# A change to a kernel

A Trainium2 kernel in Tile. Each change is traced through the code before it is run; then its result is given, and at the end why.

## The inputs

From the reference program:

~~~python
D_MODEL = 1024
BATCH = 1
SEQ = 256
DEPTH = 1
DEC_BATCH = 8
DEC_SEQ = 4
PAST_LEN = 1024
PAGE_SIZE = 128
D_PLE = 256
A_GROUPS = 4
A_WIDTH = 128
A_CHUNK = 128
A_DIM = A_GROUPS * A_WIDTH
B_HEADS = 8
B_HEAD_DIM = 64
B_DIM = B_HEADS * B_HEAD_DIM
MOBA_BLOCK = 256
MOBA_TOPK = 3
Q_BLOCK = 64
D_FF = 4 * D_MODEL
IN_DIM = 2 * A_DIM + 3 * B_DIM
EPS = 1e-6
kernel_name = "hymba_gmlp_moba_decode_step"
_drawn_inputs = setup_inputs
def setup_inputs(seed: int = 0) -> dict:
    key = jax.random.key(seed)
    ks = jax.random.split(key, 24)
    n_pages = PAST_LEN // PAGE_SIZE
    n_used = DEC_BATCH * n_pages
    n_pool = n_used + (n_used + 3) // 4
    f32 = jnp.float32
    nrm = lambda k, shp, sc: jax.random.normal(k, shp, f32) * sc
    gain = lambda k, shp: 1.0 + 0.05 * jax.random.normal(k, shp, f32)
    page_table = jax.random.permutation(ks[6], n_pool)[:n_used].reshape(DEC_BATCH, n_pages).astype(jnp.int32)
    return {
        "x_prompt": nrm(ks[0], (BATCH, SEQ, D_MODEL), 1.0),
        "x_sample": nrm(ks[1], (DEC_BATCH, DEC_SEQ, D_MODEL), 1.0),
        "p_prompt": nrm(ks[2], (DEPTH, BATCH, SEQ, D_PLE), 1.0),
        "p_sample": nrm(ks[3], (DEPTH, DEC_BATCH, DEC_SEQ, D_PLE), 1.0),
        "cache_k": nrm(ks[4], (DEPTH, n_pool, PAGE_SIZE, B_HEADS, B_HEAD_DIM), 1.0),
        "cache_v": nrm(ks[5], (DEPTH, n_pool, PAGE_SIZE, B_HEADS, B_HEAD_DIM), 1.0),
        "page_table": page_table,
        "ln1": gain(ks[7], (DEPTH, D_MODEL)),
        "w_in": nrm(ks[8], (DEPTH, D_MODEL, IN_DIM), D_MODEL ** -0.5),
        "a_v_norm": gain(ks[9], (DEPTH, A_GROUPS, A_WIDTH)),
        "a_ws": nrm(ks[10], (DEPTH, A_GROUPS, A_CHUNK, A_CHUNK), A_CHUNK ** -0.5),
        "a_bs": gain(ks[11], (DEPTH, A_GROUPS, A_CHUNK)),
        "q_norm": gain(ks[12], (DEPTH, B_HEAD_DIM)),
        "k_norm": gain(ks[13], (DEPTH, B_HEAD_DIM)),
        "w_out": nrm(ks[14], (DEPTH, A_DIM + B_DIM, D_MODEL), (A_DIM + B_DIM) ** -0.5),
        "ln2": gain(ks[15], (DEPTH, D_MODEL)),
        "w_up": nrm(ks[16], (DEPTH, D_MODEL, D_FF), D_MODEL ** -0.5),
        "w_down": nrm(ks[17], (DEPTH, D_FF, D_MODEL), D_FF ** -0.5),
        "ln3": gain(ks[18], (DEPTH, D_MODEL)),
        "w_ple_gate": nrm(ks[19], (DEPTH, D_MODEL, D_MODEL), D_MODEL ** -0.5),
        "w_ple_proj": nrm(ks[20], (DEPTH, D_PLE, D_MODEL), D_PLE ** -0.5),
        "ple_norm": gain(ks[21], (DEPTH, D_MODEL)),
    }
def setup_inputs(seed=0):
    import zlib
    import numpy as np
    out = dict(_drawn_inputs(seed))
    spreads = {}
    factors = {'a_bs': 2.705, 'q_norm': 8.0, 'ln3': 8.0, 'ple_norm': 3.587}
    for name, (base, spread) in spreads.items():
        noise = np.random.default_rng([zlib.crc32(name.encode()), seed]).standard_normal(out[name].shape)
        drawn = base * np.exp(spread * noise) if base else spread * noise
        out[name] = __import__('jax').numpy.asarray(drawn.astype(out[name].dtype))
    for name, factor in factors.items():
        out[name] = (out[name] * factor).astype(out[name].dtype)
    return out
~~~

## The kernel

This version passes the check below.

~~~python
from contextlib import ExitStack
import concourse.bass as bass
import concourse.tile as tile
from concourse import mybir
from concourse._compat import with_exitstack
F32 = mybir.dt.float32
F32R = mybir.dt.float32r
I32 = mybir.dt.int32
AF = mybir.ActivationFunctionType
OP = mybir.AluOpType
AX = mybir.AxisListType
N = 288
NP = 256
NS = 32
D = 1024
EPS = 1e-6
SCALE = 0.125
NEG = -1e30
NRAW = 4
NHI = 3
NKV = 4
NTMP = 10
LEAD = 8.0
N_IN = 20
NPOOL = 80
POOL_PAGES = (1, 4, 7)
ORDER = (
    "q q m q q k k k K k v v K v v a K a a a K u u u V u G G V G G V "
    "A - V A - K K A - K A - K o V o V V V o o O O O O"
).split()
@with_exitstack
def tile_decode_step(ctx: ExitStack, tc: tile.TileContext, w, xT, pT, kT, vP, pt, vec, const, aws, abd, abs_,
                     y_o, k_o, v_o, s_o):
    nc = tc.nc
    ctx.enter_context(tc.manual_schedule())
    pe, act, dve, pool, sp = nc.tensor, nc.scalar, nc.vector, nc.gpsimd, nc.sync
    sb = ctx.enter_context(tc.tile_pool(name="sb", bufs=1))
    ps = ctx.enter_context(tc.tile_pool(name="ps", bufs=1, space=bass.MemoryType.PSUM))
    uid = [0]
    def stile(shape, tag, bufs=1, dt=F32):
        uid[0] += 1
        return sb.tile(shape, dt, name=f"{tag}_{uid[0]}", tag=tag, bufs=bufs)
    def ptile(tag, bufs):
        uid[0] += 1
        return ps.tile([128, 512], F32, name=f"{tag}_{uid[0]}", tag=tag, bufs=bufs)
    def mm_ps():
        return ptile("mm", 3)
    def misc_ps():
        return ptile("misc", 3)
    def s_ps():
        return ptile("S", 2)
    def tmp():
        return stile([128, N], "tmp", NTMP)
    pt_sb = stile([1, 64], "pt", dt=I32)
    vec_sb = stile([128, 38], "vec")
    cst = stile([128, 476], "const")
    aws_sb = stile([128, 4, 128], "aws")
    abd_sb = stile([NS, 4, NS], "abd")
    abs_sb = stile([128, 4, 128], "abs")
    ones = stile([128, 128], "ones")
    eps = stile([128, 1], "eps")
    pool.dma_start(pt_sb, pt)
    pool.dma_start(vec_sb, vec)
    dve.memset(ones, 1.0)
    dve.memset(eps, EPS)
    heps = stile([128, 1], "heps")
    dve.memset(heps, -0.5 * EPS)
    ln1 = lambda k: vec_sb[:, k:k + 1]
    ln2 = lambda k: vec_sb[:, 8 + k:9 + k]
    ln3 = lambda k: vec_sb[:, 16 + k:17 + k]
    plen = lambda k: vec_sb[:, 24 + k:25 + k]
    avn = lambda k: vec_sb[:, 32 + k:33 + k]
    qng = vec_sb[:, 36:37]
    kng = vec_sb[:, 37:38]
    ident = cst[:, 0:128]
    cmask = cst[:, 128:256]
    blk = cst[:, 256:384]
    omask = cst[:, 384:448]
    hmask = cst[:, 448:456]
    sel = cst[:, 456:472]
    iota = cst[:, 472:476]
    h = stile([128, 8, N], "h")
    e = stile([128, 8, N], "e")
    T1 = stile([128, 4 * N], "T1")
    Qbd = stile([128, 4 * N], "T6")
    pool.memset(Qbd, 0.0)
    Qb = Qbd[:, :1024].rearrange("p (j b q h) -> p j b q h", j=4, b=8, q=4, h=8)
    NW = w.shape[0]
    raw, hi, lo = {}, {}, {}
    def load_w(c, parts=1):
        if c >= NW:
            return
        raw[c] = stile([128, 1024], "raw", NRAW)
        n = 1024 // parts
        for i in range(parts):
            sp.dma_start(raw[c][:, n * i:n * i + n], w[c][:, n * i:n * i + n])
    def split_hi(c, a=0, b=1024):
        if c >= NW:
            return
        if a == 0:
            hi[c] = stile([128, 1024], "hi", NHI, F32R)
        act.activation(hi[c][:, a:b], raw[c][:, a:b], AF.Copy)
    def split_lo(c, a=0, b=1024):
        if c >= NW:
            return
        if a == 0:
            lo[c] = stile([128, 1024], "lo", NHI, F32R)
        dve.tensor_tensor(lo[c][:, a:b], raw[c][:, a:b], hi[c][:, a:b].bitcast(F32), OP.subtract)
    kvt = {}
    pace = {"pe": 0.0, "dma": 0.0, "page": 0, "used": 0}
    def load_pages(us, tile_needed=-1):
        pace["pe"] += us
        while pace["page"] < 128:
            t, i = divmod(pace["page"], 8)
            if t >= pace["used"] + NKV or (t > tile_needed and pace["dma"] >= pace["pe"] + LEAD):
                return
            if i == 0:
                kvt[t] = stile([128, 4096], "kv", NKV)
            g, kind, n = t // 8, (t // 4) % 2, t % 4
            b4, j = i // 2, i % 2
            eng = pool if i in POOL_PAGES else sp
            idx = (4 * g + b4) * 8 + 2 * n + j
            page = eng.value_load(pt_sb[0:1, idx:idx + 1], min_val=0, max_val=NPOOL - 1)
            src = (vP if kind else kT)[bass.ds(page, 1)].rearrange("o p f -> p (o f)")
            eng.dma_start(kvt[t][:, 512 * i:512 * (i + 1)], src)
            pace["page"] += 1
            pace["dma"] += 0.73
    pending = []
    def resume(gen):
        r = next(gen, None)
        if r is not None:
            pending.append([r, gen])
    def due(n):
        while True:
            q = next((q for q in pending if q[0] == n), None)
            if q is None:
                return
            pending.remove(q)
            resume(q[1])
    def step(unit=None, weights=None, us=2.95):
        if weights is not None:
            split_hi(weights + 2)
        for q in pending:
            q[0] = q[0] - 1 if q[0] else 0
            if q[0] == 0:
                q[0] = -1
        due(-1)
        if unit is not None:
            resume(unit)
        if weights is not None:
            split_lo(weights + 2)
            load_w(weights + 2 + NRAW)
            pace["dma"] += 1.46
        load_pages(us)
        due(0)
    def drain():
        while pending:
            step()
    def mm3(out, wh, wl, xh, xl, start, stop):
        pe.matmul(out, lhsT=wh, rhs=xh, start=start, stop=False)
        pe.matmul(out, lhsT=wh, rhs=xl, start=False, stop=False)
        pe.matmul(out, lhsT=wl, rhs=xh, start=False, stop=stop)
    def split(dh, dl, src, scale=None):
        if scale is None:
            act.activation(dh, src, AF.Copy)
            dve.tensor_tensor(dl, src, dh.bitcast(F32), OP.subtract)
        else:
            act.activation(dh, src, AF.Copy, scale=scale)
            dve.scalar_tensor_tensor(dl, src, scale, dh.bitcast(F32), OP.mult, OP.subtract)
    def stat(src, lhsT):
        p = misc_ps()
        pe.matmul(p[:, :N], lhsT=lhsT, rhs=src, start=True, stop=True)
        return p[:, :N]
    def rsqrt_act(ss, count):
        y, v, y2 = tmp(), tmp(), tmp()
        act.activation(y, ss, AF.Abs_reciprocal_sqrt, bias=eps, scale=1.0 / count)
        act.activation(v, ss, AF.Identity, bias=heps, scale=-0.5 / count)
        act.activation(y2, y, AF.Square)
        return y, v, y2
    def rsqrt_dve(r, y, v, y2):
        dve.tensor_tensor(v, v, y2, OP.mult)
        dve.scalar_tensor_tensor(r, v, 1.5, y, OP.add, OP.mult)
    def g_rstd(name, acc):
        t = rsqrt_act(stat(acc, ones), D)
        yield 0
        st[name] = stile([128, N], "rs", 2)
        rsqrt_dve(st[name], *t)
    st = {}
    def k8(c, A, B, p=None):
        p = mm_ps() if p is None else p
        for k in range(8):
            s = slice(128 * k, 128 * k + 128)
            mm3(p[:, :N], hi[c][:, s], lo[c][:, s], A[:, k], B[:, k], k == 0, k == 7)
        return p[:, :N]
    p_sb = stile([128, 2, N], "T5")
    sp.dma_start(p_sb, pT)
    load_w(0, 2)
    sp.dma_start(h[:, 0:4], xT[:, 0:4])
    load_w(1)
    sp.dma_start(h[:, 4:8], xT[:, 4:8])
    load_w(2, 2)
    load_w(3)
    pool.dma_start(cst, const)
    ph = T1[:, :2 * N].bitcast(F32R).rearrange("p (k n) -> p k n", k=2)
    pl = T1[:, 2 * N:].bitcast(F32R).rearrange("p (k n) -> p k n", k=2)
    split(ph, pl, p_sb)
    for i in range(2):
        split_hi(0, 512 * i, 512 * i + 512)
        split_lo(0, 512 * i, 512 * i + 512)
    load_w(4)
    Ah = stile([128, 8, N], "Ah", dt=F32R)
    Al = stile([128, 8, N], "Al", dt=F32R)
    sqx = [stile([128, 4, N], "T2"), stile([128, 4, N], "T3")]
    xacc = [tmp(), tmp()]
    def x_split(i):
        for k in range(4 * i, 4 * i + 4):
            split(Ah[:, k], Al[:, k], h[:, k], ln1(k))
    ep = []
    def u_p(c):
        for j in range(4):
            p = [mm_ps, mm_ps, s_ps, misc_ps][j]()
            ep.append(p)
            for k in range(2):
                s = slice(512 * k + 128 * j, 512 * k + 128 * j + 128)
                mm3(p[:, :N], hi[c][:, s], lo[c][:, s], ph[:, k], pl[:, k], k == 0, k == 1)
    def e_copy(a, b):
        for m in range(a, b):
            act.activation(e[:, m], ep[m][:, :N], AF.Copy)
    u_p(0)
    x_split(0)
    split_hi(1)
    split_lo(1)
    load_w(5)
    e_copy(0, 1)
    u_p(1)
    x_split(1)
    for i in range(2):
        split_hi(2, 512 * i, 512 * i + 512)
        split_lo(2, 512 * i, 512 * i + 512)
    load_w(6)
    e_copy(1, 4)
    split_hi(3)
    split_lo(3)
    load_w(7)
    e_copy(4, 8)
    def g_x():
        for i in range(2):
            act.activation(sqx[i], h[:, 4 * i:4 * i + 4], AF.Square)
        yield 0
        for i in range(2):
            dve.tensor_reduce(xacc[i], sqx[i].rearrange("p k n -> p n k"), AX.X, OP.add)
        dve.tensor_tensor(xacc[0], xacc[0], xacc[1], OP.add)
        yield 2
        yield from g_rstd("r1", xacc[0])
    resume(g_x())
    def g_embed():
        acc = stile([128, N], "eacc")
        act.activation(acc, e[:, 0], AF.Square)
        for m in range(1, 8):
            yield 1
            q = tmp()
            act.activation(q, e[:, m], AF.Square)
            dve.tensor_tensor(acc, acc, q, OP.add)
        yield 1
        t = rsqrt_act(stat(acc, ones), D)
        yield 0
        r = stile([128, N], "rs", 2)
        rsqrt_dve(r, *t)
        for m in range(8):
            yield 1
            dve.scalar_tensor_tensor(e[:, m], e[:, m], plen(m), r, OP.mult, OP.mult)
    def in_tile(c, name, tag):
        j = (c - 2) % 4
        if j == 0:
            st[name] = stile([128, 4, N], tag)
        return j, st[name][:, j]
    def u_qk(c, name, tag, g):
        p = k8(c, Ah, Al, s_ps() if c == 3 else None)
        yield {2: 3, 3: 2}.get(c, 1)
        j, dst = in_tile(c, name, tag)
        dve.tensor_tensor(dst, p, st["r1"], OP.mult)
        sq = tmp()
        act.activation(sq, dst, AF.Square)
        yield 2 if c in (4, 5) else 1
        t = rsqrt_act(stat(sq, blk), 64)
        yield 0
        r = tmp()
        rsqrt_dve(r, *t)
        dve.scalar_tensor_tensor(dst, dst, g, r, OP.mult, OP.mult)
        if name == "q":
            for hh in range(2):
                pp = slice(64 * hh, 64 * hh + 64)
                src = dst[pp, NP:N].rearrange("p (b q) -> p b q", b=8)
                if hh:
                    act.activation(Qb[pp, j, :, :, 2 * j + hh], src, AF.Copy)
                else:
                    dve.tensor_copy(Qb[pp, j, :, :, 2 * j + hh], src)
        elif j == 3:
            yield 2
            act.dma_start(k_o, st["k"])
    def nat(src, dst_p, dst_s):
        p = misc_ps()
        for c in range(2):
            pe.transpose(p[:, 128 * c:128 * c + 128], src[:, 128 * c:128 * c + 128], ident)
        pe.transpose(p[0:NS, 256:384], src[:, NP:N], ident)
        act.activation(dst_p, p[:, 0:256].rearrange("p (c f) -> p c f", c=2), AF.Copy)
        act.activation(dst_s, p[0:NS, 256:384], AF.Copy)
    vn_p = stile([128, 2, 512], "vnp")
    vn_s = stile([NS, 512], "vns")
    def u_v(c):
        p = k8(c, Ah, Al)
        yield 1
        j, dst = in_tile(c, "v", "T4")
        dve.tensor_tensor(dst, p, st["r1"], OP.mult)
        yield 1
        f = slice(128 * j, 128 * j + 128)
        nat(dst, vn_p[:, :, f], vn_s[:, f])
        if j == 3:
            act.dma_start(v_o, st["v"])
    def u_a(c):
        p = k8(c, Ah, Al)
        yield 1
        j, dst = in_tile(c, "a", "T5")
        dve.tensor_tensor(dst, p, st["r1"], OP.mult)
        act.activation(dst, dst, AF.Gelu_apprx_tanh)
        sq = stile([128, 384], "PP" if j < 2 else "PPT", 2)[:, :N]
        act.activation(sq, dst, AF.Square)
        st[f"sq{j}"] = sq
        if j < 3:
            return
        for j in range(4):
            if j % 2 == 0:
                yield 1
            t = rsqrt_act(stat(st[f"sq{j}"], ones), 128)
            r = tmp()
            rsqrt_dve(r, *t)
            dst = st["a"][:, j]
            dve.scalar_tensor_tensor(dst, dst, avn(j), r, OP.mult, OP.mult)
        for j in range(4):
            if j % 2 == 0:
                yield 1
            t = stile([128, 384], "PP" if j < 2 else "PPT", 2)
            st[f"an{j}"] = t
            nat(st["a"][:, j], t[:, :256].rearrange("p (c f) -> p c f", c=2), t[0:NS, 256:384])
        yield 1
        act.dma_start(s_o, st["a"][:, :, NP:N])
    def u_u(c):
        p = k8(c, Ah, Al)
        yield 1
        j, dst = in_tile(c, "u", "T1")
        dve.tensor_tensor(dst, p, st["r1"], OP.mult)
        act.activation(dst, dst, AF.Gelu_apprx_tanh)
    def mix():
        if "m" not in st:
            st["m"] = (stile([128, 8, N], "Ah", dt=F32R), stile([128, 8, N], "Al", dt=F32R))
        return st["m"]
    def u_g(g):
        an = st[f"an{g}"]
        p = misc_ps()
        for c in range(2):
            pe.matmul(p[:, 128 * c:128 * c + 128], lhsT=an[:, 128 * c:128 * c + 128], rhs=aws_sb[:, g, :],
                      start=True, stop=True)
        pe.matmul(p[:, NP:N], lhsT=an[0:NS, 256:384], rhs=abd_sb[:, g, :], start=True, stop=True)
        yield 1
        Mh, Ml = mix()
        t = tmp()
        dve.tensor_tensor(t[:, :NP].rearrange("p (c t) -> p c t", c=2), p[:, :NP].rearrange("p (c t) -> p c t", c=2),
                          abs_sb[:, g:g + 1, :].to_broadcast([128, 2, 128]), OP.add)
        dve.tensor_tensor(t[:, NP:].rearrange("p (b t) -> p b t", b=8), p[:, NP:N].rearrange("p (b t) -> p b t", b=8),
                          abs_sb[:, g:g + 1, 0:4].to_broadcast([128, 8, 4]), OP.add)
        dve.tensor_tensor(t, t, st["u"][:, g], OP.mult)
        act.activation(Mh[:, g], t, AF.Copy)
        yield 0
        dve.tensor_tensor(Ml[:, g], t, Mh[:, g].bitcast(F32), OP.subtract)
    def u_A(j):
        qn, kn = st["q"], st["k"]
        S = []
        for hh in range(2):
            pp = slice(64 * hh, 64 * hh + 64)
            p = misc_ps()
            S.append(p)
            tp = (64 * hh, 0)
            pe.matmul(p[:, 0:128], lhsT=qn[pp, j, 0:128], rhs=kn[pp, j, 0:128], start=True, stop=False,
                      tile_position=tp)
            pe.matmul(p[:, 0:128], lhsT=ident, rhs=cmask, start=False, stop=True)
            pe.matmul(p[:, 256:512], lhsT=qn[pp, j, 128:256], rhs=kn[pp, j, 0:256], start=True, stop=False,
                      tile_position=tp)
            pe.matmul(p[:, 384:512], lhsT=ident, rhs=cmask, start=False, stop=True)
        yield 1
        mx = stile([128, 4], "pmx", 2)
        sm = stile([128, 4], "psm", 2)
        P = [stile([128, 384], "PP", 2) for _ in range(2)]
        for hh in range(2):
            dve.tensor_reduce(mx[:, 2 * hh:2 * hh + 1], S[hh][:, 0:128], AX.X, OP.max)
            dve.tensor_reduce(mx[:, 2 * hh + 1:2 * hh + 2], S[hh][:, 256:512], AX.X, OP.max)
        dve.tensor_scalar(mx, mx, -SCALE, None, op0=OP.mult)
        for hh in range(2):
            act.activation(P[hh][:, 0:128], S[hh][:, 0:128], AF.Exp, bias=mx[:, 2 * hh:2 * hh + 1], scale=SCALE,
                           accum_out=sm[:, 2 * hh:2 * hh + 1])
            act.activation(P[hh][:, 128:384], S[hh][:, 256:512], AF.Exp, bias=mx[:, 2 * hh + 1:2 * hh + 2],
                           scale=SCALE, accum_out=sm[:, 2 * hh + 1:2 * hh + 2])
        yield 0
        dve.reciprocal(sm, sm)
        for hh in range(2):
            dve.tensor_scalar(P[hh][:, 0:128], P[hh][:, 0:128], sm[:, 2 * hh:2 * hh + 1], None, op0=OP.mult)
            dve.tensor_scalar(P[hh][:, 128:384], P[hh][:, 128:384], sm[:, 2 * hh + 1:2 * hh + 2], None, op0=OP.mult)
        yield 1
        PT = []
        for hh in range(2):
            p = misc_ps()
            for c in range(3):
                pe.transpose(p[:, 128 * c:128 * c + 128], P[hh][:, 128 * c:128 * c + 128], ident)
            PT.append(stile([128, 384], "PPT", 2))
            if hh:
                dve.tensor_copy(PT[hh], p[:, 0:384])
            else:
                act.activation(PT[hh], p[:, 0:384], AF.Copy)
        yield 1
        Mh, Ml = mix()
        p = misc_ps()
        for hh in range(2):
            f = slice(128 * j + 64 * hh, 128 * j + 64 * hh + 64)
            pp = slice(64 * hh, 64 * hh + 64)
            pe.matmul(p[pp, 0:256], lhsT=vn_p[:, 0, f], rhs=PT[hh][:, 0:256], start=True, stop=False,
                      tile_position=(0, 64 * hh))
            pe.matmul(p[pp, 128:256], lhsT=vn_p[:, 1, f], rhs=PT[hh][:, 256:384], start=False, stop=True,
                      tile_position=(0, 64 * hh))
        yield 1
        split(Mh[:, 4 + j, :NP], Ml[:, 4 + j, :NP], p[:, 0:256])
    def u_K(t):
        g, n = t // 8, t % 4
        kt = kvt[t].rearrange("p (b j c s) -> p b j c s", b=4, j=2, c=4)
        if n % 2 == 0:
            st[f"S{n // 2}"] = s_ps()
        S = st[f"S{n // 2}"]
        c0 = 256 * (n % 2)
        for j in range(4):
            for b in range(4):
                q0 = 256 * j + 128 * g + 32 * b
                pe.matmul(S[32 * b:32 * b + 32, c0:c0 + 256].rearrange("p (j s) -> p j s", j=2),
                          lhsT=Qbd[:, q0:q0 + 32], rhs=kt[:, b, :, j, :],
                          start=j == 0, stop=j == 3, tile_position=(0, 32 * b))
        if n == 3:
            po = misc_ps()
            for j in range(4):
                pe.matmul(po[:, 0:NS], lhsT=Qbd[:, 256 * j + 128 * g:256 * j + 128 * g + 128],
                          rhs=st["k"][:, j, NP:N], start=j == 0, stop=j == 3)
        pace["used"] += 1
        yield 1
        if n == 0:
            st["bs"] = stile([128, 4], "bs", 2)
            st["bm"] = stile([128, 5], "bm", 2)
            st["ow"] = stile([128, NS], "ow", 2)
        bs, bm, ow = st["bs"], st["bm"], st["ow"]
        dve.tensor_reduce(bs[:, n:n + 1], S[:, c0:c0 + 256], AX.X, OP.add)
        dve.tensor_reduce(bm[:, n:n + 1], S[:, c0:c0 + 256], AX.X, OP.max)
        if n < 3:
            return
        S0, S1 = st["S0"], st["S1"]
        dve.tensor_tensor(ow, po[:, 0:NS], omask[:, 32 * g:32 * g + 32], OP.add)
        dve.tensor_reduce(bm[:, 4:5], ow, AX.X, OP.max)
        P = stile([128, 4 * N], "T4")
        s1 = stile([128, 8], "s1", 2)
        w4 = stile([128, 4], "w4", 2)
        b5 = stile([128, 5], "b5", 2)
        dve.tensor_reduce(s1[:, 0:1], bs, AX.X, OP.min)
        dve.scalar_tensor_tensor(w4, bs, s1[:, 0:1], iota, OP.is_le, OP.mult)
        dve.tensor_reduce(s1[:, 1:2], w4, AX.X, OP.max)
        dve.tensor_scalar(b5[:, 0:4], w4, s1[:, 1:2], NEG, op0=OP.is_equal, op1=OP.mult)
        dve.memset(b5[:, 4:5], 0.0)
        dve.tensor_tensor(bm, bm, b5, OP.add)
        dve.tensor_reduce(s1[:, 2:3], bm, AX.X, OP.max)
        dve.tensor_scalar(b5, b5, s1[:, 2:3], SCALE, op0=OP.subtract, op1=OP.mult)
        sm = stile([128, 5], "sm", 2)
        for n in range(4):
            act.activation(P[:, 256 * n:256 * n + 256], (S0, S1)[n // 2][:, 256 * (n % 2):256 * (n % 2) + 256],
                           AF.Exp, bias=b5[:, n:n + 1], scale=SCALE, accum_out=sm[:, n:n + 1])
        act.activation(P[:, 1024:1056], ow, AF.Exp, bias=b5[:, 4:5], scale=SCALE, accum_out=sm[:, 4:5])
        yield 0
        rs = stile([128, 1], "rsum", 2)
        dve.tensor_reduce(rs, sm, AX.X, OP.add)
        dve.reciprocal(rs, rs)
        st[f"rs{g}"] = rs
        yield 1
        PT = stile([128, 4 * N], "PT")
        for i in range(2):
            p = misc_ps()
            for c in range(4):
                pe.transpose(p[:, 128 * c:128 * c + 128], P[:, 512 * i + 128 * c:512 * i + 128 * c + 128], ident)
            if i:
                dve.tensor_copy(PT[:, 512 * i:512 * i + 512], p)
            else:
                act.activation(PT[:, 512 * i:512 * i + 512], p, AF.Copy)
        p = misc_ps()
        pe.transpose(p[0:NS, 0:128], P[:, 1024:1056], ident)
        dve.tensor_copy(PT[0:NS, 1024:1152], p[0:NS, 0:128])
        st[f"PT{g}"] = PT
    def u_V(t):
        g, n = t // 8, t % 4
        PT, vt = st[f"PT{g}"], kvt[t]
        if n == 0:
            st["O"] = s_ps()
            for b in range(4):
                pe.matmul(st["O"][32 * b:32 * b + 32, :], lhsT=PT[0:NS, 1024 + 32 * b:1056 + 32 * b], rhs=vn_s,
                          start=True, stop=False, tile_position=(0, 32 * b))
        O = st["O"]
        for j in range(2):
            for b in range(4):
                c = 128 * (2 * n + j) + 32 * b
                v0 = 512 * (2 * b + j)
                pe.matmul(O[32 * b:32 * b + 32, :], lhsT=PT[:, c:c + 32], rhs=vt[:, v0:v0 + 512],
                          start=False, stop=n == 3 and j == 1, tile_position=(0, 32 * b))
        pace["used"] += 1
        if n < 3:
            return
        yield 1
        Om = stile([128, 4 * N], "T4")[:, :512]
        dve.scalar_tensor_tensor(Om.rearrange("p (h d) -> p h d", h=8), O.rearrange("p (h d) -> p h d", h=8),
                                 st[f"rs{g}"], hmask[:, :, None].to_broadcast([128, 8, 64]), OP.mult, OP.mult)
        yield 1
        Mh, Ml = mix()
        p = misc_ps()
        for j in range(4):
            pe.matmul(p[:, 16 * j:16 * j + 16], lhsT=Om[:, 128 * j:128 * j + 128], rhs=sel, start=True, stop=True)
        yield 1
        tk = slice(NP + 16 * g, NP + 16 * g + 16)
        split(Mh[:, 4:8, tk], Ml[:, 4:8, tk], p[:, 0:64].rearrange("p (j t) -> p j t", j=4))
    def u_out(c, half):
        Mh, Ml = mix()
        i = (c - 22) % 4
        P = []
        for jj in range(2):
            p = mm_ps()
            P.append(p)
            for k in range(4):
                s = slice(256 * k + 128 * jj, 256 * k + 128 * jj + 128)
                mm3(p[:, :N], hi[c][:, s], lo[c][:, s], Mh[:, 4 * half + k], Ml[:, 4 * half + k], k == 0, k == 3)
        yield 1
        for jj in range(2):
            m = 2 * i + jj
            dve.tensor_tensor(h[:, m], h[:, m], P[jj][:, :N], OP.add)
            if half:
                if jj == 0:
                    st[f"L{i}"] = stile([128, 4 * N], f"T{i + 1}")
                t = st[f"L{i}"].bitcast(F32R).rearrange("p (k s n) -> p k s n", k=2, s=2)
                residual(m, t[:, jj, 0], t[:, jj, 1], ln2(m), pool if 0 < m < 7 else dve)
    def residual(m, dh, dl, g, eng):
        split(dh, dl, h[:, m], g)
        if m == 0:
            st["acc"] = stile([128, N], "acc", 1)
            act.activation(st["acc"], h[:, m], AF.Square)
        else:
            q = tmp()
            act.activation(q, h[:, m], AF.Square)
            eng.tensor_tensor(st["acc"], st["acc"], q, OP.add)
    def mask_aws():
        pool.dma_start(aws_sb, aws)
        pool.dma_start(abd_sb, abd)
        pool.dma_start(abs_sb, abs_.partition_broadcast(128))
        pool.affine_select(out=aws_sb, in_=aws_sb, pattern=[[0, 4], [1, 128]], compare_op=OP.is_ge, fill=0.0, base=0,
                           channel_multiplier=-1)
        pool.affine_select(out=abd_sb, in_=abd_sb, pattern=[[0, 4], [1, NS]], compare_op=OP.is_ge, fill=0.0, base=0,
                           channel_multiplier=-1)
    wn, kn, cnt = 2, 0, {"g": 0, "A": 0}
    units = {
        "q": lambda c: u_qk(c, "q", "T2", qng), "k": lambda c: u_qk(c, "k", "T3", kng), "v": u_v, "a": u_a,
        "u": u_u, "o": lambda c: u_out(c, 0), "O": lambda c: u_out(c, 1),
    }
    for op in ORDER:
        if op in units:
            step(units[op](wn), wn)
            wn += 1
        elif op in "KV":
            load_pages(0, kn)
            step((u_K if op == "K" else u_V)(kn), us=2.1)
            kn += 1
        elif op in "GA":
            step((u_g if op == "G" else u_A)(cnt.setdefault(op, 0)), us=1.0 if op == "G" else 2.0)
            cnt[op] += 1
        elif op == "-":
            step(us=1.0)
        elif op == "m":
            mask_aws()
    hid = []
    for s in range(4):
        t = stile([128, 4096], "kv", NKV)
        hid += [t[:, 2 * N * i:2 * N * i + 2 * N] for i in range(7)]
    for nm in ("T5", "T6"):
        t = stile([128, 4 * N], nm)
        hid += [t[:, 2 * N * i:2 * N * i + 2 * N] for i in range(2)]
    hid = [t.bitcast(F32R).rearrange("p (s n) -> p s n", s=2) for t in hid]
    class Parts:
        def __init__(self, s):
            self.s = s
        def __getitem__(self, ix):
            k = ix[1]
            return st[f"L{k // 2}"].bitcast(F32R).rearrange("p (k s n) -> p k s n", k=2, s=2)[:, k % 2, self.s]
    def u_up(c, m):
        if m == 1:
            yield from ()
        p = k8(c, Parts(0), Parts(1))
        yield 2 if m == 0 else 1
        t, r = tmp(), tmp()
        dve.tensor_tensor(t, p, st["r2"], OP.mult)
        dve.scalar_tensor_tensor(r, t, 0.0, t, OP.max, OP.mult)
        act.activation(hid[m][:, 0], r, AF.Copy)
        yield 0
        dve.tensor_tensor(hid[m][:, 1], r, hid[m][:, 0].bitcast(F32), OP.subtract)
    def rstd_at(n, name):
        yield n
        yield from g_rstd(name, st["acc"])
    def u_dn(c, m, kg):
        if kg == 0:
            st["dp"] = mm_ps()
        p = st["dp"]
        for k in range(8):
            s = slice(128 * k, 128 * k + 128)
            x = hid[8 * kg + k]
            mm3(p[:, :N], hi[c][:, s], lo[c][:, s], x[:, 0], x[:, 1], kg == 0 and k == 0, kg == 3 and k == 7)
        if kg < 3:
            return
        yield 1
        dve.tensor_tensor(h[:, m], h[:, m], p[:, :N], OP.add)
        residual(m, Gh[:, m], Gl[:, m], ln3(m), dve)
    def u_gate(c, m):
        p = k8(c, Gh, Gl)
        yield 2 if m == 0 else 1
        t = tmp()
        dve.tensor_tensor(t, p, st["r3"], OP.mult)
        act.activation(t, t, AF.Sigmoid)
        dve.tensor_tensor(t, t, e[:, m], OP.mult)
        dve.tensor_tensor(h[:, m], t, h[:, m], OP.add)
        sp.dma_start(y_o[:, m], h[:, m])
    for m in range(32):
        if m == 1:
            resume(rstd_at(1, "r2"))
        step(u_up(wn, m), wn)
        wn += 1
    Gh = stile([128, 8, N], "Ah", dt=F32R)
    Gl = stile([128, 8, N], "Al", dt=F32R)
    for m in range(8):
        for kg in range(4):
            if (m, kg) == (0, 2):
                resume(g_embed())
            step(u_dn(wn, m, kg), wn)
            wn += 1
    for m in range(8):
        if m == 1:
            resume(rstd_at(1, "r3"))
        step(u_gate(wn, m), wn)
        wn += 1
    drain()
def _constants():
    import numpy as np
    c = np.zeros((128, 476), np.float32)
    i = np.arange(128)
    c[:, 0:128] = np.eye(128)
    c[:, 128:256] = np.where(i[None, :] <= i[:, None], 0.0, NEG)
    c[:, 256:384] = (i[:, None] // 64 == i[None, :] // 64)
    b4, q = i // 32, (i % 32) // 8
    for g in range(2):
        key = np.arange(32)
        ok = (key[None, :] // 4 == (4 * g + b4)[:, None]) & (key[None, :] % 4 <= q[:, None])
        c[:, 384 + 32 * g:416 + 32 * g] = np.where(ok, 0.0, NEG)
    c[:, 448:456] = (i[:, None] % 8 == np.arange(8)[None, :])
    c[:, 456:472] = (i[:, None] // 8 == np.arange(16)[None, :])
    c[:, 472:476] = np.arange(1, 5)[None, :]
    return c
def kernel(x_prompt, x_sample, p_prompt, p_sample, cache_k, cache_v, page_table,
           ln1, w_in, a_v_norm, a_ws, a_bs, q_norm, k_norm, w_out,
           ln2, w_up, w_down, ln3, w_ple_gate, w_ple_proj, ple_norm):
    import numpy as np
    import concourse.bacc as _bacc
    from concourse.bass_utils import run_bass_kernel_spmd as _run
    A = lambda a: np.asarray(a)
    x = np.concatenate([A(x_prompt).reshape(NP, D), A(x_sample).reshape(NS, D)])
    p = np.concatenate([A(p_prompt).reshape(NP, 256), A(p_sample).reshape(NS, 256)])
    feat = lambda a: a.T.reshape(-1, 128, N).transpose(1, 0, 2)
    def chunks(m, kt, nf):
        a = A(m)
        a = a.reshape(a.shape[0] // (128 * kt), kt, 128, a.shape[1] // nf, nf)
        return a.transpose(3, 0, 2, 1, 4).reshape(-1, 128, 1024)
    wi = A(w_in)[0]
    cols = [wi[:, s:s + 512] for s in (1024, 1536, 2048, 512, 0)]
    wo = A(w_out)[0]
    wall = np.concatenate(
        [chunks(A(w_ple_proj)[0], 2, 512)] + [chunks(c, 8, 128) for c in cols]
        + [chunks(wo[:512], 4, 256), chunks(wo[512:], 4, 256), chunks(A(w_up)[0], 8, 128),
           chunks(A(w_down)[0], 8, 128), chunks(A(w_ple_gate)[0], 8, 128)])
    kc = A(cache_k)[0].reshape(NPOOL, 128, 4, 2, 64).transpose(0, 3, 4, 2, 1).reshape(NPOOL, 128, 512)
    vc = A(cache_v)[0].reshape(NPOOL, 128, 512)
    c8 = lambda a: A(a).reshape(-1, 128).T
    vec = np.concatenate([c8(ln1), c8(ln2), c8(ln3), c8(ple_norm), A(a_v_norm)[0].T,
                          np.tile(A(q_norm)[0], 2)[:, None], np.tile(A(k_norm)[0], 2)[:, None]], axis=1)
    ws = A(a_ws)[0]
    aws = ws.transpose(2, 0, 1)
    abd = np.zeros((8, 4, 4, 8, 4), np.float32)
    for b in range(8):
        abd[b, :, :, b, :] = ws[:, :4, :4].transpose(2, 0, 1)
    ins = {
        "w": wall, "xT": feat(x), "pT": feat(p), "kT": kc, "vP": vc,
        "pt": A(page_table).reshape(1, 64), "vec": vec, "const": _constants(),
        "aws": aws, "abd": abd.reshape(NS, 4, NS), "abs": A(a_bs)[0],
    }
    ins = {k: np.ascontiguousarray(v) for k, v in ins.items()}
    outs = {"y_o": (128, 8, N), "k_o": (128, 4, N), "v_o": (128, 4, N), "s_o": (128, 4, NS)}
    nc = _bacc.Bacc("TRN2", target_bir_lowering=False, num_devices=1)
    args = [nc.dram_tensor(k, v.shape, mybir.dt.from_np(v.dtype), kind="ExternalInput").ap() for k, v in ins.items()]
    args += [nc.dram_tensor(k, s, F32, kind="ExternalOutput").ap() for k, s in outs.items()]
    with tile.TileContext(nc) as tc:
        tile_decode_step(tc, *args)
    r = _run(nc, [ins], core_ids=[0]).results[0]
    tok = lambda a: np.ascontiguousarray(np.asarray(a).transpose(2, 1, 0).reshape(a.shape[2], -1))
    y, k, v, s = (tok(r[n]) for n in outs)
    return (y[:NP].reshape(1, NP, D), y[NP:].reshape(8, 4, D),
            k[:NP].reshape(1, 1, NP, 8, 64), v[:NP].reshape(1, 1, NP, 8, 64),
            k[NP:].reshape(1, 8, 4, 8, 64), v[NP:].reshape(1, 8, 4, 8, 64),
            s.reshape(1, 8, 4, 4, 128))
~~~

## The check

Each version is built for the chip and then run in the instruction-level simulator with its race detector on. The run must end, and the outputs must be finite and agree with the reference within bounds. A version can fail by a data race, a semaphore race, a deadlock, NaN or inf, wrong values, a read of memory that it has not written, or a refusal by the build. The simulator fills memory that was never written with NaN and refuses most reads of bytes that still belong to an earlier tile. Tile gives a tile its slot at its first write; tiles of one tag take their slots in the order in which the code first writes them, while other ready work may be reordered; a deadlock over slots is found when the kernel is built.

## Change 1, to the kernel above

~~~diff
--- before.py
+++ after.py
@@ -25,8 +25,8 @@
 NPOOL = 80
 POOL_PAGES = (1, 4, 7)
 ORDER = (
-    "q q m q q k k k K k v v K v v a K a a a K u u u V u G G V G G V "
-    "A - V A - K K A - K A - K o V o V V V o o O O O O"
+    "q q m q q k k k K k v K v v K v K u u u V u a V a a V a V - - - G G K G G K "
+    "A K A K A A - V o V o V o V o - - O O O O"
 ).split()
 @with_exitstack
 def tile_decode_step(ctx: ExitStack, tc: tile.TileContext, w, xT, pT, kT, vP, pt, vec, const, aws, abd, abs_,
@@ -129,22 +129,21 @@
     def resume(gen):
         r = next(gen, None)
         if r is not None:
-            pending.append([r, gen])
-    def due(n):
+            pending.append([int(r), 2 if r == 0 else int(2 * r) % 2, gen])
+    def due(phase):
         while True:
-            q = next((q for q in pending if q[0] == n), None)
+            q = next((q for q in pending if q[0] == 0 and q[1] == phase), None)
             if q is None:
                 return
             pending.remove(q)
-            resume(q[1])
+            resume(q[2])
     def step(unit=None, weights=None, us=2.95):
         if weights is not None:
             split_hi(weights + 2)
         for q in pending:
-            q[0] = q[0] - 1 if q[0] else 0
-            if q[0] == 0:
-                q[0] = -1
-        due(-1)
+            q[0] = max(q[0] - 1, 0)
+        due(0)
+        due(1)
         if unit is not None:
             resume(unit)
         if weights is not None:
@@ -152,7 +151,7 @@
             load_w(weights + 2 + NRAW)
             pace["dma"] += 1.46
         load_pages(us)
-        due(0)
+        due(2)
     def drain():
         while pending:
             step()
@@ -250,7 +249,7 @@
         for i in range(2):
             dve.tensor_reduce(xacc[i], sqx[i].rearrange("p k n -> p n k"), AX.X, OP.add)
         dve.tensor_tensor(xacc[0], xacc[0], xacc[1], OP.add)
-        yield 2
+        yield 2.5
         yield from g_rstd("r1", xacc[0])
     resume(g_x())
     def g_embed():
@@ -261,7 +260,7 @@
             q = tmp()
             act.activation(q, e[:, m], AF.Square)
             dve.tensor_tensor(acc, acc, q, OP.add)
-        yield 1
+        yield 1.5
         t = rsqrt_act(stat(acc, ones), D)
         yield 0
         r = stile([128, N], "rs", 2)
@@ -281,7 +280,7 @@
         dve.tensor_tensor(dst, p, st["r1"], OP.mult)
         sq = tmp()
         act.activation(sq, dst, AF.Square)
-        yield 2 if c in (4, 5) else 1
+        yield 2.5 if c in (4, 5) else 1.5
         t = rsqrt_act(stat(sq, blk), 64)
         yield 0
         r = tmp()
@@ -312,7 +311,7 @@
         yield 1
         j, dst = in_tile(c, "v", "T4")
         dve.tensor_tensor(dst, p, st["r1"], OP.mult)
-        yield 1
+        yield 1.5
         f = slice(128 * j, 128 * j + 128)
         nat(dst, vn_p[:, :, f], vn_s[:, f])
         if j == 3:
@@ -328,17 +327,18 @@
         st[f"sq{j}"] = sq
         if j < 3:
             return
+        for i in range(2):
+            yield 1.5
+            ts = [rsqrt_act(stat(st[f"sq{j}"], ones), 128) for j in (2 * i, 2 * i + 1)]
+            yield 0
+            for j in (2 * i, 2 * i + 1):
+                r = tmp()
+                rsqrt_dve(r, *ts[j % 2])
+                dst = st["a"][:, j]
+                dve.scalar_tensor_tensor(dst, dst, avn(j), r, OP.mult, OP.mult)
         for j in range(4):
             if j % 2 == 0:
-                yield 1
-            t = rsqrt_act(stat(st[f"sq{j}"], ones), 128)
-            r = tmp()
-            rsqrt_dve(r, *t)
-            dst = st["a"][:, j]
-            dve.scalar_tensor_tensor(dst, dst, avn(j), r, OP.mult, OP.mult)
-        for j in range(4):
-            if j % 2 == 0:
-                yield 1
+                yield 1.5
             t = stile([128, 384], "PP" if j < 2 else "PPT", 2)
             st[f"an{j}"] = t
             nat(st["a"][:, j], t[:, :256].rearrange("p (c f) -> p c f", c=2), t[0:NS, 256:384])
@@ -389,7 +389,11 @@
         yield 1
         mx = stile([128, 4], "pmx", 2)
         sm = stile([128, 4], "psm", 2)
-        P = [stile([128, 384], "PP", 2) for _ in range(2)]
+        if j % 2:
+            t = stile([128, 4 * N], "T5")
+            P = [t[:, 0:384], t[:, 384:768]]
+        else:
+            P = [stile([128, 384], "PP", 2) for _ in range(2)]
         for hh in range(2):
             dve.tensor_reduce(mx[:, 2 * hh:2 * hh + 1], S[hh][:, 0:128], AX.X, OP.max)
             dve.tensor_reduce(mx[:, 2 * hh + 1:2 * hh + 2], S[hh][:, 256:512], AX.X, OP.max)
@@ -404,18 +408,21 @@
         for hh in range(2):
             dve.tensor_scalar(P[hh][:, 0:128], P[hh][:, 0:128], sm[:, 2 * hh:2 * hh + 1], None, op0=OP.mult)
             dve.tensor_scalar(P[hh][:, 128:384], P[hh][:, 128:384], sm[:, 2 * hh + 1:2 * hh + 2], None, op0=OP.mult)
-        yield 1
-        PT = []
+        yield 1.5
+        if j % 2:
+            t = stile([128, 4 * N], "T1")
+            PT = [t[:, 0:384], t[:, 384:768]]
+        else:
+            PT = [stile([128, 384], "PPT", 2) for _ in range(2)]
         for hh in range(2):
             p = misc_ps()
             for c in range(3):
                 pe.transpose(p[:, 128 * c:128 * c + 128], P[hh][:, 128 * c:128 * c + 128], ident)
-            PT.append(stile([128, 384], "PPT", 2))
             if hh:
                 dve.tensor_copy(PT[hh], p[:, 0:384])
             else:
                 act.activation(PT[hh], p[:, 0:384], AF.Copy)
-        yield 1
+        yield 1.5
         Mh, Ml = mix()
         p = misc_ps()
         for hh in range(2):
@@ -459,7 +466,7 @@
         S0, S1 = st["S0"], st["S1"]
         dve.tensor_tensor(ow, po[:, 0:NS], omask[:, 32 * g:32 * g + 32], OP.add)
         dve.tensor_reduce(bm[:, 4:5], ow, AX.X, OP.max)
-        P = stile([128, 4 * N], "T4")
+        P = stile([128, 4 * N], "T4" if g else "T5")
         s1 = stile([128, 8], "s1", 2)
         w4 = stile([128, 4], "w4", 2)
         b5 = stile([128, 5], "b5", 2)
@@ -481,7 +488,7 @@
         dve.tensor_reduce(rs, sm, AX.X, OP.add)
         dve.reciprocal(rs, rs)
         st[f"rs{g}"] = rs
-        yield 1
+        yield 2.5
         PT = stile([128, 4 * N], "PT")
         for i in range(2):
             p = misc_ps()
@@ -517,7 +524,7 @@
         Om = stile([128, 4 * N], "T4")[:, :512]
         dve.scalar_tensor_tensor(Om.rearrange("p (h d) -> p h d", h=8), O.rearrange("p (h d) -> p h d", h=8),
                                  st[f"rs{g}"], hmask[:, :, None].to_broadcast([128, 8, 64]), OP.mult, OP.mult)
-        yield 1
+        yield 1.5
         Mh, Ml = mix()
         p = misc_ps()
         for j in range(4):
@@ -607,7 +614,7 @@
         yield 0
         dve.tensor_tensor(hid[m][:, 1], r, hid[m][:, 0].bitcast(F32), OP.subtract)
     def rstd_at(n, name):
-        yield n
+        yield n + 0.5
         yield from g_rstd(name, st["acc"])
     def u_dn(c, m, kg):
         if kg == 0:
@@ -681,7 +688,7 @@
         a = a.reshape(a.shape[0] // (128 * kt), kt, 128, a.shape[1] // nf, nf)
         return a.transpose(3, 0, 2, 1, 4).reshape(-1, 128, 1024)
     wi = A(w_in)[0]
-    cols = [wi[:, s:s + 512] for s in (1024, 1536, 2048, 512, 0)]
+    cols = [wi[:, s:s + 512] for s in (1024, 1536, 2048, 0, 512)]
     wo = A(w_out)[0]
     wall = np.concatenate(
         [chunks(A(w_ple_proj)[0], 2, 512)] + [chunks(c, 8, 128) for c in cols]
~~~

### Trace

1. Diff by hunk.
- `ORDER`: new unit sequence, u before a.
- `resume`/`due`/`step`: entries become [count, phase, gen]; phases 0 and 1 run before the unit, phase 2 at the end.
- `g_x`, `g_embed`, `u_qk`, `u_v`: waits move to half steps (misc banks, tmp).
- `u_a`: statistics in two pairs, each with a `yield 0` (tmp, misc, PP, PPT).
- `u_A`: for odd j, P goes to T5 and PT to T1; even j allocates both PPT tiles first.
- `u_K`: P in T5 for g=0, T4 for g=1; `yield 2.5` before the transposes.
- `u_V`, `rstd_at`: half-step waits.
- `cols`: 0 before 512.

2. Number the steps (m takes none): 1-4 q, 5-7 k, 8 K, 9 k, 10 v, 11 K, 12-13 v, 14 K, 15 v, 16 K, 17-19 u, 20 V, 21 u, 22 a, 23 V, 24-25 a, 26 V, 27 a, 28 V, 29-31 idle, 32-33 G, 34 K, 35-36 G, 37 K, 38 A, 39 K, 40 A, 41 K, 42-43 A, 44 idle, 45 V, 46 o, 47 V, 48 o, 49 V, 50 o, 51 V, 52 o, 53-54 idle, 55-58 O. The K/V pattern is KKKK VVVV KKKK VVVV, which matches `(t // 4) % 2`. There are 28 weight units, c=2..29. u takes c=14..17 and a takes 18..21, so `(c - 2) % 4` still starts at 0 for each. `cols` places column 0 (u) fourth and 512 (a) fifth, so the weights follow the names.

3. Can the scheduler lose an entry? `int(r)` with `int(2 * r) % 2`: 1 gives (1,0), 1.5 gives (1,1), 2.5 gives (2,1), 3 gives (3,0), 0 gives (0,2). `max(q[0] - 1, 0)` keeps a leftover (0,2) until `due(2)`. A phase 0 or 1 resume makes only counts of at least 1, or phase 2. Nothing is skipped, and `drain` ends.

4. Is r1 ready? `resume(g_x())` leaves (0,2), so the reduces now run at the end of step 1, not its start. `yield 2.5` lands in step 3 phase 1, and `st["r1"]` is set in step 3 phase 2. c=2 (`yield 3`), c=3 (`yield 2`) and c=4 all read it in step 4 phase 0, later. The q tile takes T2 in step 4, after `sqx` was read in step 1.

5. Live tmp tiles, 10 slots. Step 5 phase 1: squares of c=2..5 plus y, v, y2 of c=2 make 7. After that statistic the c=2 square is free, and c=3 brings the count to 9. Its square then frees too, and two r tiles in phase 2 give 10 at most. At step 7 the squares of c=5,6,7 plus six are 9, then fewer. In step 29, `ts` holds six, with squares in PP/PPT. Even were slots handed out in a ring, square c=6 would wait only for the statistic of c=4, whose inputs do not come from it. No cycle.

6. Do the q and k consumers see complete tiles? c=5 writes `Qb` in step 7 phase 2; K0 is the unit of step 8. c=9 runs in step 9, is scaled in step 10, gets its statistic in 11 phase 1 and is normalised in 11 phase 2. K3 reads `st["k"]` in step 16, and `k_o` leaves in 13.

7. T5 lifetimes. `p_sb` dies in the prologue. P of g=0 is written in step 17 phase 0 and transposed in 19 phase 1. a is first written in 23 phase 0, last read by `s_o` in 33 phase 0. A1 writes in 41 phase 0, transposes in 42 phase 1. A3 writes in 44, transposes in 45; hid comes later. No old access follows a new first write.

8. T4: v from step 11, last `nat` and `v_o` in 17. Om of g=0 in 29, read 30. P of g=1 in 42 phase 0, transposed 44 phase 1. Om again in 52, read 53; L3 after 58. T1: ph/pl, u from 18 to 37 (G3 finishes), A1 PT 42 to 43, A3 PT 45 to 46, L0 in 56. Both tags are disjoint in time.

9. PT: V4 in step 20 needs `st["PT0"]`, made in 19 phase 1, and `vn_s`, complete in 17 phase 1. PT1 comes in 44 phase 1, before V12 at 45 and after PT0's last read at 28. Every column read is written: P fills 0:1056, and PT rows 0:NS fill 1024:1152.

10. `u_a`. Squares: 23, 25, 26, 28. Pair 0 gets statistics in 29 phase 1 and scaling in 29 phase 2; pair 1 in step 30. The comprehension's j is local, and `ts[j % 2]` maps 2,3 to 0,1. an0/an1 take PP in 31 phase 1, an2/an3 take PPT in 32 phase 1. G0 to G3 read at 32, 33, 35, 36. A0 takes PP at 39 and PPT at 40; A2 takes PP at 43 (A0's read ended at 40) and PPT at 44 (A0's product at 41).

11. Three misc banks, tightest places. Step 30 phase 1: the V7 product holds one until 31 phase 0, while `stat` tiles are drained at once by ACT. Step 41: the A0 product and `po` are held, both read in 42 phase 0. Step 43: the A1 product in phase 1 plus two A3 score banks fill all three. Is a fourth taken before a read? Phase 2 of 43 holds only A2's DVE scaling. In 44 phase 0 A1's `split` and A3's reads come first, and the transposes of K11 and A2 wait for phase 1. Exactly three are enough.

12. S banks: S0/S1 of g=0 are last read in 17; O starts at 20 and is read at 29. K8 at 34 and K10 at 39 take them; exps end in 42 phase 0, before V12. mm: each product is read in the next phase 0, as two-bank `u_out` units require.

13. Ah/Al: x parts are last read by c=21 at step 27; mix is first written by V7's `split` in 31. O at 55 needs Mh 4..7: A3's product is split at 47, V15's at 54 phase 0. `o` needs 0..3, finished at 37.

14. kv: `t >= pace["used"] + NKV` still bars a tile before its predecessor's matmuls, and `load_pages(0, kn)` forces the needed one. DMA queues wait only for instructions issued earlier.

15. Tail: `rstd_at` resumes in phase 1 of step m=1. The accumulator was finished in phase 0 of m=0, and r2/r3 are set in phase 2, before the `yield 2` consumer in m=2 phase 0. The embedding statistic moves within its step; its rs slot was r1's, last used at 28.

16. Rules: the T5 and T1 views are fp32 SBUF operands starting at partition 0. The Trainium skill says TensorE writes only PSUM; the transposes still do, and no matmul flag changed. No tag grows.

17. Weighing: no fault is found. The riskiest new access is A3's use of the last misc banks beside A1's product; `yield 1.5` before the transposes closes it, since all three are read in phase 0 first. The forecast is that the version should pass.

Verdict before the run: it passes the check (chance of passing: 90 in 100).

### Result

The version passed the check.

## Why change 1 passed

A near version deadlocked:

~~~text
DeadlockException: Deadlock detected!
Tile raw_325_2809 (needed by I-2810, InstDMACopy from kernel.py::96) is waiting for a slot of tag 'raw' of pool 'sb' (bufs=4); all of that tag's slots are held by raw_200_1663, raw_206_1747, raw_212_1803, raw_217_1896.
Tile misc_305_2647 (needed by I-2648, InstMatmult from kernel.py::497) is waiting for a slot of tag 'misc' of pool 'ps' (bufs=3); all of that tag's slots are held by misc_297_2593, misc_302_2611, misc_303_2616.
If the tiles on a line above must be live at the same time, raise bufs= for their tag or give some of them another tag.
  line 718, in kernel: with tile.TileContext(nc) as tc:
~~~

From that version to this one (the hunks that bear on the fault; 10 others are left out):

~~~diff
--- before.py
+++ after.py
@@ -130,20 +130,19 @@
         r = next(gen, None)
         if r is not None:
-            pending.append([r, gen])
-    def due(n):
+            pending.append([int(r), 2 if r == 0 else int(2 * r) % 2, gen])
+    def due(phase):
         while True:
-            q = next((q for q in pending if q[0] == n), None)
+            q = next((q for q in pending if q[0] == 0 and q[1] == phase), None)
             if q is None:
                 return
             pending.remove(q)
-            resume(q[1])
+            resume(q[2])
     def step(unit=None, weights=None, us=2.95):
         if weights is not None:
             split_hi(weights + 2)
         for q in pending:
-            q[0] = q[0] - 1 if q[0] else 0
-            if q[0] == 0:
-                q[0] = -1
-        due(-1)
+            q[0] = max(q[0] - 1, 0)
+        due(0)
+        due(1)
         if unit is not None:
             resume(unit)
@@ -313,5 +312,5 @@
         j, dst = in_tile(c, "v", "T4")
         dve.tensor_tensor(dst, p, st["r1"], OP.mult)
-        yield 1
+        yield 1.5
         f = slice(128 * j, 128 * j + 128)
         nat(dst, vn_p[:, :, f], vn_s[:, f])
@@ -468,5 +467,5 @@
         dve.tensor_tensor(ow, po[:, 0:NS], omask[:, 32 * g:32 * g + 32], OP.add)
         dve.tensor_reduce(bm[:, 4:5], ow, AX.X, OP.max)
-        P = stile([128, 4 * N], "T4")
+        P = stile([128, 4 * N], "T4" if g else "T5")
         s1 = stile([128, 8], "s1", 2)
         w4 = stile([128, 4], "w4", 2)
@@ -490,5 +489,5 @@
         dve.reciprocal(rs, rs)
         st[f"rs{g}"] = rs
-        yield 2
+        yield 2.5
         PT = stile([128, 4 * N], "PT")
         for i in range(2):
~~~

The tight place is the three `misc` banks around the `-` after the last `A`. One step earlier, head pair 1's product takes one bank and pair 3's scores take two. The last K unit then wants a bank for its `pe.transpose`. In the passing version `yield 2.5` puts those transposes in `due(1)`. Pair 1's `split` and pair 3's softmax, both behind `yield 1`, run in `due(0)` and read all three banks first.

In the near version `yield 2` and the single `due(-1)` resumed entries in list order, and the K entry was oldest. The uids fit: `misc_297` is the product, 298 to 301 are pair 2's `mx`, `sm` and two P tiles, `misc_302` and `misc_303` are the scores, 304 is `PT`, and `misc_305` is the transpose output. The message names the tiles and tag; their owners are a recount. The instructions that read the three held banks (pair 1's `split`, pair 3's reduces and exponentials) likely stood behind `PT`'s copies on ACT and DVE. `raw_325` is likely a follow-on.

The rule, from the task text and message, is that a tile needs a free slot at its first write.

The phases also put `nat` of the last v after the first softmax in the same step. P with tag `T4` would then be written before v's last read. `"T4" if g else "T5"` prevents that; P left in `T4` under phases was not run.

On a chip. No chip run of this version is shown, and a pass in the simulator leaves that open.

The trace in hindsight. The forecast was right. Step 11 decided it: it counted exactly three banks at step 43 and saw "the transposes of K11 and A2 wait for phase 1".

Step 17 is false where it says "`yield 1.5` before the transposes closes it": the K11 transposes, the ones that hung in the near version, stand behind `yield 2.5`. Pair 2's stand behind `yield 1.5`, and its entry came last in the near version's list.

Steps 7 and 8 give the right times but do not say that v and P would have met in `T4` at step 17.

Step 12 is false where it says that each `mm` product is read in the next phase 0: c=2 waits behind `yield 3`, the first up and gate products wait behind `yield 2`, and `u_dn` keeps one bank over four steps. This does no harm here. Step 5 overcounts step 7: the square of c=5 is free before the second three tiles are taken, so the peak is at most 8, not 9.

Step 14's sentence on DMA queues rests on no printed line. The pass shows, for the check, that ten `tmp` slots and the kv order suffice.

To carry over. Under `manual_schedule`, when resumable stages share a small PSUM tag, list for each step which tiles are held and in what order stages resume, and check that, when all banks are held, every reader of one of them is issued before a stage that needs a new one. After adding phases, recheck tags whose last read and next first write fall in the same step.
